# A change to a kernel

A Trainium2 kernel in Tile for eight cores. Each change is traced through the code before it is run; then its result is given, and at the end why.

## The inputs

From the reference program:

~~~python
D_MODEL = 1024
BATCH = 1
SEQ = 1024
DEPTH = 1
DN_HEADS = 8
DN_HEAD_DIM = 128
DN_WIDTH = DN_HEADS * DN_HEAD_DIM
CONV_K = 4
CHUNK = 64
S5_WIDTH = D_MODEL // 2
S5_GROUP = 16
S5_GROUPS = S5_WIDTH // S5_GROUP
S5_STATE = 64
EPS = 1e-6
IN_COLS = 4 * DN_WIDTH + 2 * DN_HEADS + 2 * S5_WIDTH + 2 * D_MODEL
kernel_name = 'hybrid_deltanet_s5_adaln_block'
_drawn_inputs = setup_float32
def setup_float32(seed: int = 0) -> dict:
    key = jax.random.key(0)
    ks = jax.random.split(key, 24)
    nrm = jax.random.normal
    L_, D_ = DEPTH, D_MODEL
    dt_dn = jnp.exp(jax.random.uniform(ks[4], (L_, DN_HEADS), minval=np.log(1e-3), maxval=np.log(1e-1)))
    lam_re = -0.5 + 0.01 * nrm(ks[8], (L_, S5_GROUPS, S5_STATE))
    lam_im = jnp.broadcast_to(np.pi * jnp.arange(S5_STATE, dtype=jnp.float32), (L_, S5_GROUPS, S5_STATE))
    return {
        'x': nrm(ks[0], (BATCH, SEQ, D_)),
        'c': nrm(ks[1], (BATCH, D_)),
        'w_ada': nrm(ks[2], (L_, D_, 3 * D_)) * (0.5 * D_ ** -0.5),
        'b_ada': 0.01 * nrm(ks[3], (L_, 3 * D_)),
        'w_in': nrm(ks[5], (L_, D_, IN_COLS)) * D_ ** -0.5,
        'dn_conv_w': nrm(ks[6], (L_, CONV_K, 3 * DN_WIDTH)) * CONV_K ** -0.5,
        'dn_a_log': jnp.log(jax.random.uniform(ks[7], (L_, DN_HEADS), minval=1.0, maxval=16.0)),
        'dn_dt_bias': dt_dn + jnp.log(-jnp.expm1(-dt_dn)),
        'dn_norm_w': 1.0 + 0.02 * nrm(ks[9], (L_, DN_HEAD_DIM)),
        'w_proj_a': nrm(ks[10], (L_, DN_WIDTH, D_)) * DN_WIDTH ** -0.5,
        's5_lambda_re': lam_re,
        's5_lambda_im': lam_im,
        's5_log_dt': jax.random.uniform(ks[11], (L_, S5_GROUPS), minval=np.log(1e-3), maxval=np.log(1e-1)),
        's5_b_re': nrm(ks[12], (L_, S5_GROUPS, S5_STATE, S5_GROUP)) * (2 * S5_GROUP) ** -0.5,
        's5_b_im': nrm(ks[13], (L_, S5_GROUPS, S5_STATE, S5_GROUP)) * (2 * S5_GROUP) ** -0.5,
        's5_c_re': nrm(ks[14], (L_, S5_GROUPS, S5_GROUP, S5_STATE)) * S5_STATE ** -0.5,
        's5_c_im': nrm(ks[15], (L_, S5_GROUPS, S5_GROUP, S5_STATE)) * S5_STATE ** -0.5,
        's5_d': nrm(ks[16], (L_, S5_WIDTH)),
        's5_glu_w': nrm(ks[17], (L_, S5_WIDTH, S5_WIDTH)) * S5_WIDTH ** -0.5,
        's5_glu_b': 0.01 * nrm(ks[18], (L_, S5_WIDTH)),
        'w_proj_b': nrm(ks[19], (L_, S5_WIDTH, D_)) * S5_WIDTH ** -0.5,
        'w_out': nrm(ks[20], (L_, D_, D_)) * D_ ** -0.5,
        'final_norm_w': 1.0 + 0.02 * nrm(ks[21], (D_,)),
    }
def setup_float32(seed=0):
    import zlib
    import numpy as np
    out = dict(_drawn_inputs(seed))
    spreads = {}
    factors = {'b_ada': 8.0,
     'dn_norm_w': 22.071,
     's5_lambda_re': 64.0,
     's5_lambda_im': 43.816,
     's5_log_dt': 54.088,
     's5_b_re': 54.088,
     's5_b_im': 62.424,
     's5_c_re': 54.032,
     's5_c_im': 60.472,
     's5_glu_b': 64.0,
     'final_norm_w': 7.864,
     's5_glu_w': 3.725}
    for name, (base, spread) in spreads.items():
        noise = np.random.default_rng([zlib.crc32(name.encode()), seed]).standard_normal(out[name].shape)
        drawn = base * np.exp(spread * noise) if base else spread * noise
        out[name] = __import__('jax').numpy.asarray(drawn.astype(out[name].dtype))
    for name, factor in factors.items():
        out[name] = (out[name] * factor).astype(out[name].dtype)
    return out
def setup_inputs():
    return {k: jnp.asarray(v).astype(jnp.bfloat16) for k, v in setup_float32(0).items()}
~~~

## The kernel

This version passes the check below. Parts that the changes do not touch are left out, as marked.

~~~python
import math
import numpy as np
import concourse.bass as bass
import concourse.tile as tile
from concourse import mybir
from concourse.libnrt import PhysicalAddress, get_dma_mask_from_physical, logical_to_physical_core_id
BF = mybir.dt.bfloat16
F32 = mybir.dt.float32
ALU = mybir.AluOpType
AF = mybir.ActivationFunctionType
# ... lines 11 to 17 stand in the diff
]
NWARM = 13
ENGINES = {mybir.EngineType.PE, mybir.EngineType.Activation, mybir.EngineType.DVE, mybir.EngineType.Pool}
ALL = ("core_a", "core_b", "hbm")
def input_shard_spec():
    return {
        "w_ada": (None, None, ALL),
        "b_ada": (None, ALL),
        "dn_a_log": (None, ALL),
        "dn_dt_bias": (None, ALL),
        "s5_lambda_re": (None, ALL, None),
        "s5_lambda_im": (None, ALL, None),
        "s5_log_dt": (None, ALL),
        "s5_b_re": (None, ALL, None, None),
        "s5_b_im": (None, ALL, None, None),
        "s5_c_re": (None, ALL, None, None),
        "s5_c_im": (None, ALL, None, None),
        "s5_d": (None, ALL),
    }
def _np_bf(a):
    import ml_dtypes
    return np.ascontiguousarray(a).astype(ml_dtypes.bfloat16)
def _consts():
    i = np.arange(128)
    ident = np.eye(128, dtype=np.float32)
    triu = (i[:, None] <= i[None, :]).astype(np.float32)
    masks = []
    for b in (1, 2, 4, 8, 16, 32, 64):
        j, c = i[:, None], i[None, :]
        blk = (j // (2 * b) == c // (2 * b)) & (j % (2 * b) < b) & (c % (2 * b) >= b)
        masks.append(ident - blk.astype(np.float32))
# ... lines 49 to 63 left out
def kernel(tc: tile.TileContext, ins: dict, outs: list) -> None:
# ... lines 65 to 72 left out
    V, S, G, T, SY = nc.vector, nc.scalar, nc.gpsimd, nc.tensor, nc.sync
    from contextlib import ExitStack
    with ExitStack() as es:
        sb_ = es.enter_context(tc.tile_pool(name="sb", bufs=1))
# ... lines 77 to 81 left out
            def tile(self, sh, dt, name):
                return sb_.tile(sh, dt, name=name, tag=share.get(name, name))
        sb = _Pool()
# ... lines 85 to 89 left out
        def ps(dt=F32, n=512):
            return pb.tile([128, n], dt, name="ps", tag="ps")
        def psa(dt=F32, n=512):
            return pa.tile([128, n], dt, name="psa", tag="psa")
        def psz(sh, dt=F32):
            return pz.tile(sh, dt, name="psz", tag="psz")
# ... lines 96 to 103 left out
        S.dma_start(out=cT[:], in_=ins["c"][0].rearrange("(p k) -> p k", p=128))
        wada = sb.tile([128, 8, 384], BF, name="wada")
        SY.dma_start(out=wada[:], in_=ins["w_ada"][0].rearrange("(p k) n -> p k n", p=128))
        bada = sb.tile([128, 3], BF, name="bada")
        S.dma_start(out=bada[:], in_=ins["b_ada"][0].rearrange("(j p) -> p j", p=128), allow_slow_non_contiguous=True)
        ca = sb.tile([128, 512], BF, name="ca")
        S.dma_start(out=ca[:], in_=ca_d[:, :])
        identb = ca[:, 0:128]
        S.preload_act_table_set("natural_log_exp_and_others")
        xt = sb.tile([128, 8, 1024], BF, name="xt")
        xv = ins["x"][0].rearrange("(a p) c -> p a c", p=128)
        for a in range(0, 8, 2):
            SY.dma_start(out=xt[:, a : a + 2, :], in_=xv[:, a : a + 2, :])
# ... lines 117 to 135 left out
        G.dma_start(out=LP[:, 0:64], in_=ins["s5_lambda_re"][0])
        G.dma_start(out=LP[:, 64:128], in_=ins["s5_lambda_im"][0])
        G.dma_start(out=LP[:, 144:145], in_=ins["s5_log_dt"][0].unsqueeze(1))
        G.dma_start(out=LP[:, 128:144], in_=ins["s5_d"][0].rearrange("(g i) -> g i", g=4))
        adb = sb.tile([128, 2], BF, name="adb")
        G.dma_start(out=adb[:, 0:1], in_=ins["dn_a_log"][0].partition_broadcast(128))
        G.dma_start(out=adb[:, 1:2], in_=ins["dn_dt_bias"][0].partition_broadcast(128))
# ... lines 143 to 164 left out
        G.memset(epsc[:], EPS)
        hpi = sb.tile([128, 1], F32, name="hpi")
        G.memset(hpi[:], 0.5 * math.pi)
        nhalf = s8("nhalf")
        G.memset(nhalf[:], -0.5)
# ... lines 170 to 179 left out
        psm = psz([128, 4])
        for j in range(3):
            for k in range(8):
                T.matmul(psm[:, j : j + 1], lhsT=wada[:, k, j * 128 : j * 128 + 128], rhs=cT[:, k : k + 1], start=k == 0, stop=k == 7)
        mymod = sb.tile([128, 3], F32, name="mymod")
        TT(out=mymod[:], in0=psm[:, 0:3], in1=bada[:], op=ALU.add)
        (recv,) = ccm.sems
        inc = ccm.remote_dma_broadcast_einops(mod[:], mymod[:], remote_sem=recv, repeat="R p f -> S p R f")
        ccm.wait_inc(recv, inc, acquire=[mod[:]])
# ... lines 189 to 191 left out
        warm = psz([128, 384])
        for i in range(NWARM):
            T.matmul(warm[:], lhsT=wada[:, 0, 0:128], rhs=wada[:, 1, :], start=True, stop=True)
        ss, rs = s8("ss"), s8("rs")
        dg = sb.tile([128, 8, 128], BF, name="dg")
        hT = sb.tile([128, 8, 1024], BF, name="hT")
        tp = {}
        def stat(a):
            junk = sb.tile([128, 1024], BF, name="junk%d" % (a % 2))
            if a % 2 == 0:
                S.activation(out=junk[:], in_=xt[:, a, :], func=AF.Square, accum_out=ss[:, a : a + 1])
            else:
                V.scalar_tensor_tensor(out=junk[:], in0=xt[:, a, :], scalar=1.0, in1=xt[:, a, :], op0=ALU.mult, op1=ALU.mult, accum_out=ss[:, a : a + 1])
        def rsd(hf, part):
            a4 = slice(hf * 4, hf * 4 + 4)
            if part:
                for b in range(hf * 4, hf * 4 + 4):
                    V.tensor_scalar(out=dg[:, b, :], in0=identb, scalar1=rs[:, b : b + 1], scalar2=None, op0=ALU.mult)
                return
            S.activation(out=rs[:, a4], in_=ss[:, a4], func=AF.Ln, scale=1.0 / 1024, bias=epsc[:])
            S.activation(out=rs[:, a4], in_=rs[:, a4], func=AF.Exp, scale=-0.5)
        def xtr(hf, k):
            p = tp[hf, k] = psa() if hf or k % 6 < 4 else ps()
            for a4 in range(4):
                a = hf * 4 + a4
                T.matmul(p[:, a4 * 128 : a4 * 128 + 128], lhsT=xt[:, a, k * 128 : k * 128 + 128], rhs=dg[:, a, :], start=True, stop=True)
        def xev(hf, k):
            o = hT[:, k, hf * 512 : hf * 512 + 512]
            p = tp.pop((hf, k))
            if k % 2 == 0:
                S.activation(out=o, in_=p[:], func=AF.Identity, scale=sc1[:, k : k + 1], bias=modf[:, k : k + 1])
            else:
                V.tensor_scalar(out=o, in0=p[:], scalar1=sc1[:, k : k + 1], scalar2=modf[:, k : k + 1], op0=ALU.mult, op1=ALU.add)
# ... lines 225 to 237 left out
        plp = psz([128, 4, 4])
        i4 = identb[0:4, 0:4]
        LX = sb.tile([4, 384], BF, name="LX")
        G.tensor_copy(out=LX[:, 0:256].rearrange("p (a e f) -> p a e f", a=2, e=2), in_=LP[:, 0:128].rearrange("p (a f) -> p a f", a=2).unsqueeze(2).to_broadcast([4, 2, 2, 64]))
        G.tensor_copy(out=LX[:, 256:384].rearrange("p (e f) -> p e f", e=8), in_=LP[:, 128:144].unsqueeze(1).to_broadcast([4, 8, 16]))
# ... lines 243 to 246 left out
        S.copy(out=pls[:], in_=plp[:])
        li, dcol = pls[:, 1, :], pls[:, 2, :]
        lr, dt_, lrdt, phi, phi8, hph = (st(n) for n in ("lr", "dt_", "lrdt", "phi", "phi8", "hph"))
        G.tensor_scalar(out=lr[:], in0=pls[:, 0, :], scalar1=-1e-4, scalar2=None, op0=ALU.min)
        S.activation(out=dt_[:], in_=pls[:, 3, :], func=AF.Exp)
        G.tensor_tensor(out=phi[:], in0=li, in1=dt_[:], op=ALU.mult)
        G.tensor_tensor(out=lrdt[:], in0=lr[:], in1=dt_[:], op=ALU.mult)
        G.tensor_scalar(out=phi[:], in0=phi[:], scalar1=1.0 / TWO_PI, scalar2=None, op0=ALU.mult)
        lp = st("lp", (128, 4, 16))
        G.tensor_tensor(out=lp[:], in0=lrdt[:].unsqueeze(2).to_broadcast([128, 4, 16]), in1=pw.unsqueeze(1).to_broadcast([128, 4, 16]), op=ALU.mult)
        def frac(dst, src, sh):
            r_ = sb.tile([128] + sh, F32, name="fr%d" % int(np.prod(sh)))
            G.tensor_scalar(out=r_[:], in0=src, scalar1=MAG, scalar2=-MAG, op0=ALU.add, op1=ALU.add)
            G.tensor_tensor(out=dst, in0=src, in1=r_[:], op=ALU.subtract)
        frac(phi[:], phi[:], [4])
        G.tensor_scalar(out=phi8[:], in0=phi[:], scalar1=8.0, scalar2=None, op0=ALU.mult)
        frac(phi8[:], phi8[:], [4])
        G.tensor_scalar(out=hph[:], in0=phi[:], scalar1=0.5, scalar2=None, op0=ALU.mult)
        ang = st("ang", (128, 4, 144))
        G.tensor_tensor(out=ang[:, :, 0:16], in0=phi[:].unsqueeze(2).to_broadcast([128, 4, 16]), in1=pw.unsqueeze(1).to_broadcast([128, 4, 16]), op=ALU.mult)
        G.tensor_tensor(out=ang[:, :, 16:144], in0=phi8[:].unsqueeze(2).to_broadcast([128, 4, 128]), in1=iota1.unsqueeze(1).to_broadcast([128, 4, 128]), op=ALU.mult)
        frac(ang[:], ang[:], [4, 144])
        V.tensor_scalar(out=sc1[:], in0=modf[:, 8:16], scalar1=1.0, scalar2=None, op0=ALU.add)
        xev(0, 0)
        xev(0, 1)
        rsd(1, 1)
        xtr(0, 6)
        xtr(0, 7)
        for k in range(2, 4):
            xev(0, k)
            xtr(1, k - 2)
        for k in range(4, 8):
            xev(0, k)
            if k >= 6:
                xtr(1, k - 4)
        for k in range(4):
            xev(1, k)
            xtr(1, k + 4)
        pu = [ps(), None]
        pk_ = [None, None]
        def pj(p, w, hf, m=128, mid=None):
            for k in range(8):
                T.matmul(p[0:m, :], lhsT=w[:, k, 0:m], rhs=hT[:, k, hf * 512 : hf * 512 + 512], start=k == 0, stop=k == 7)
                if k == 3 and mid:
                    mid()
        pj(pu[0], wub, 0, 80)
        for k in range(4, 8):
# ... lines 294 to 303 stand in the diff
        G.memset(cz[:, :, :, 0:1], 0.0)
        bas = sb.tile([80, 1024], F32, name="bas")
        uT = sb.tile([64, 8, 128], BF, name="uT")
        u_d = dr.tile([8, 16, 4, 128], BF, name="u_d")
        U = sb.tile([128, 4, 128], BF, name="U")
        def uev(hf, p):
            V.tensor_copy(out=bas[64:80, hf * 512 : hf * 512 + 512], in_=p[64:80, :])
            S.copy(out=uT[:, :, hf * 64 : hf * 64 + 64].rearrange("p s b -> p b s"), in_=p[0:64, :].rearrange("p (b s) -> p b s", s=8))
        B12 = st("B12", (128, 2, 4, 16))
        Ca = sb.tile([64, 2, 128], BF, name="Ca")
        C12 = sb.tile([128, 2, 4, 16], BF, name="C12")
        fab = st("fab", (128, 4, 144))
        V.tensor_copy(out=Ca[:, 0, 0:64], in_=Cn[:, 0, :])
        V.tensor_scalar(out=Ca[:, 0, 64:128], in0=Cn[:, 1, :], scalar1=-1.0, scalar2=None, op0=ALU.mult)
        V.tensor_scalar(out=Ca[:, 1, 0:64], in0=Cn[:, 1, :], scalar1=-1.0, scalar2=None, op0=ALU.mult)
        V.tensor_scalar(out=Ca[:, 1, 64:128], in0=Cn[:, 0, :], scalar1=-1.0, scalar2=None, op0=ALU.mult)
        triub = sb.tile([128, 128], BF, name="triub")
        V.tensor_copy(out=triub[:], in_=triuf)
        uev(0, pu[0])
        pcw = psz([128, 12], BF)
        T.transpose(pcw[:], cw12[:], identb[0:12, 0:12])
        cwf = sb.tile([128, 12], F32, name="cwf")
        V.tensor_copy(out=cwf[:], in_=pcw[:])
        pB = psz([128, 2, 64])
        selT, selB, selN = ca[0:64, 128:256], ca[0:64, 192:320], ca[0:64, 320:448]
        Bre, Bim = Bs[:, 0].rearrange("p g i -> p (g i)"), Bs[:, 1].rearrange("p g i -> p (g i)")
        T.matmul(pB[:, 0, :], lhsT=selT, rhs=Bre, start=True, stop=False)
        T.matmul(pB[:, 0, :], lhsT=selB, rhs=Bim, start=False, stop=True)
        T.matmul(pB[:, 1, :], lhsT=selN, rhs=Bim, start=True, stop=False)
        T.matmul(pB[:, 1, :], lhsT=selB, rhs=Bre, start=False, stop=True)
        order = {"q": 0, "k": 1, "v": 2}
        cdg = sb.tile([128, 3, 4, 128], BF, name="cdg")
        def mkdiag(eng, b):
            for j in range(4):
                eng.tensor_scalar(out=cdg[:, b, j, :], in0=identb, scalar1=cwf[:, 3 * j + b : 3 * j + b + 1], scalar2=None, op0=ALU.mult)
        mkdiag(V, 1)
        S.copy(out=B12[:].rearrange("p a g i -> p a (g i)"), in_=pB[:])
        V.scalar_tensor_tensor(out=fab[:], in0=ang[:], scalar=-1.0, in1=ang[:], op0=ALU.mult, op1=ALU.max)
        pu[1] = ps()
# ... lines 343 to 345 left out
        def zinit(L):
            for g in range(2):
                G.tensor_copy(out=Zl[L][g][:], in_=identb.unsqueeze(1).to_broadcast([128, 4, 128]))
# ... lines 349 to 354 left out
        G.tensor_copy(out=hown[:], in_=hT[:, :, bass.ds(pid * 128, 128)])
        dgg = sb.tile([128, 8, 128], BF, name="dgg")
        for k in range(8):
            G.tensor_scalar(out=dgg[:, k, :], in0=identb, scalar1=modf[:, 16 + k : 17 + k], scalar2=0.5, op0=ALU.mult, op1=ALU.mult)
        wgb = sb.tile([128, 8, 1024], BF, name="wgb")
        for k in range(0, 8, 4):
            SY.dma_start(out=wgb[:, k : k + 4, :], in_=winv[:, k : k + 4, 6160:7184])
        wzb = sb.tile([128, 8, 512], BF, name="wzb")
        SY.dma_start(out=wzb[:], in_=winv[:, :, 4624:5136])
        glw = sb.tile([128, 4, 512], BF, name="glw")
        SY.dma_start(out=glw[:], in_=ins["s5_glu_w"][0].rearrange("(k p) c -> p k c", p=128))
        wpb = sb.tile([128, 4, 1024], BF, name="wpb")
        SY.dma_start(out=wpb[:], in_=ins["w_proj_b"][0].rearrange("(k p) c -> p k c", p=128))
        xo = sb.tile([128, 1024], BF, name="xo")
        SY.dma_start(out=xo[:], in_=ins["x"][0, bass.ds(pid * 128, 128), :])
        fnw = sb.tile([128, 1024], BF, name="fnw")
        SY.dma_start(out=fnw[:], in_=ins["final_norm_w"][:].partition_broadcast(128))
# ... lines 372 to 378 left out
        def hproj(w, hf, cell):
            cell.append(ps())
            for k in range(8):
                T.matmul(cell[0][:], lhsT=w[:, k, :], rhs=hT[:, k, hf * 512 : hf * 512 + 512], start=k == 0, stop=k == 7)
                if k == 3:
                    yield 1
        def gen_pre(nm):
            for hf in range(2):
                c_ = []
                yield from hproj(win[nm], hf, c_)
                yield 2
                S.copy(out=pre[nm][:, 3 + hf * 512 : 515 + hf * 512], in_=c_[0][:])
                yield 0
        def gen_conv(nm):
            for hf in range(2):
                p = conv(nm, hf, ps)
                yield 2
                silu(nm, hf, p)
                yield 0
# ... lines 398 to 405 left out
        def gen_kt():
            pk = psz([128, 1024], BF)
            for c in range(8):
                T.transpose(pk[:, c * 128 : c * 128 + 128], kr[:, c * 128 : c * 128 + 128], identb)
            yield
            for c in range(4):
                S.activation(out=KA[0][:, c, 0:128], in_=pk[:, c * 128 : c * 128 + 128], func=AF.Identity, scale=kds[:, c : c + 1])
            yield
            for c in range(4, 8):
                S.activation(out=KA[1][:, c - 4, 0:128], in_=pk[:, c * 128 : c * 128 + 128], func=AF.Identity, scale=kds[:, c : c + 1])
            yield
            for c in range(8):
                S.activation(out=Kb[:, c, :], in_=pk[:, c * 128 : c * 128 + 128], func=AF.Identity, scale=kbs[:, c : c + 1])
                if c == 3:
                    yield
        def gen_dt():
            for g in range(2):
                p = psz([128, 512])
                for c4 in range(4):
                    T.matmul(p[:, c4 * 128 : c4 * 128 + 128], lhsT=DD[:, g * 4 + c4, :], rhs=identb, start=True, stop=False)
                    T.matmul(p[:, c4 * 128 : c4 * 128 + 128], lhsT=identb, rhs=identb, start=False, stop=True)
                yield
                S.copy(out=DT[:, g * 4 : g * 4 + 4, :].rearrange("p c d -> p (c d)"), in_=p[:])
        def gen_kq():
            for g in range(2):
                p = psz([128, 512])
# ... lines 432 to 434 left out
                yield
                TT(out=KA[g][:, :, 128:256], in0=r3(p), in1=DT[:, g * 4 : g * 4 + 4, :], op=ALU.mult)
        def gen_qn():
            S.activation(out=sqq[:], in_=qr[:], func=AF.Square)
            TT(out=qd[:], in0=qr[:], in1=EB[:], op=ALU.mult)
            yield
        def gen_qn2():
            psq = psz([128, 8])
            for c in range(8):
                T.matmul(psq[:, c : c + 1], lhsT=sqq[:, c * 128 : c * 128 + 128], rhs=ones[:, 0:1], start=True, stop=True)
            V.tensor_scalar(out=eq[:], in0=psq[:], scalar1=EPS, scalar2=128.0 * EPS, op0=ALU.add, op1=ALU.mult)
            yield
        def gen_vt():
            pv = psz([128, 1024], BF)
            for c in range(8):
                T.transpose(pv[:, c * 128 : c * 128 + 128], act["v"][:, c * 128 : c * 128 + 128], identb)
            yield
            for c in range(4):
                S.activation(out=Vb[:, c, :], in_=pv[:, c * 128 : c * 128 + 128], func=AF.Identity, scale=rk[:, c : c + 1])
            TT(out=Vb[:, 4:8, :], in0=pv[:, 512:1024].rearrange("p (c d) -> p c d", c=4), in1=rk[:, 4:8].unsqueeze(2).to_broadcast([128, 4, 128]), op=ALU.mult)
        def gen_z():
            for hf in range(2):
                c_ = []
                yield from hproj(win["z"], hf, c_)
                yield 2
                S.activation(out=zs[:, hf * 512 : hf * 512 + 512], in_=c_[0][:], func=AF.Silu)
                yield 0
# ... lines 462 to 464 left out
        def gen_gate(n):
            p = ps()
            for m in range(4):
                for k in range(8):
                    w_ = wga[n][:, k, m * 128 : m * 128 + 128] if n < 2 else wgb[:, k, n % 2 * 512 + m * 128 : n % 2 * 512 + m * 128 + 128]
                    T.matmul(p[:, m * 128 : m * 128 + 128], lhsT=w_, rhs=hown[:, k, :], start=k == 0, stop=k == 7)
                if m % 2:
                    yield 2 if m == 3 else 1
            S.activation(out=tg[:, n * 512 : n * 512 + 512], in_=p[:], func=AF.Tanh, scale=0.5)
        def gen_zb():
            p = ps()
            for m in range(4):
                for k in range(8):
                    T.matmul(p[:, m * 128 : m * 128 + 128], lhsT=wzb[:, k, m * 128 : m * 128 + 128], rhs=hown[:, k, :], start=k == 0, stop=k == 7)
                if m % 2:
                    yield 2 if m == 3 else 1
            S.activation(out=zb[:].rearrange("p m t -> p (m t)"), in_=p[:], func=AF.Silu)
        def gen_gB():
            for hf in range(2):
                p = ps()
                for r in range(4):
                    T.matmul(p[:, r * 128 : r * 128 + 128], lhsT=ones[:], rhs=dgg[:, hf * 4 + r, :], start=True, stop=True)
                if hf:
                    yield 2
                S.copy(out=gB[:, hf * 512 : hf * 512 + 512], in_=p[:])
        wts = {}
        def gen_wo():
            wts["wo"] = [sb.tile([128, 8, 512], BF, name="wo%d" % i) for i in range(2)]
            for i in range(2):
                SY.dma_start(out=wts["wo"][i][:], in_=ins["w_out"][0].rearrange("(k p) c -> p k c", p=128)[:, :, 512 * i : 512 * i + 512])
            return
            yield
        def gen_wpa():
            wts["wpa"] = sb.tile([128, 8, 1024], BF, name="wpa")
            for k in range(0, 8, 4):
                SY.dma_start(out=wts["wpa"][:, k : k + 4, :], in_=ins["w_proj_a"][0].rearrange("(k p) c -> p k c", p=128)[:, k : k + 4, :])
            return
            yield
# ... lines 503 to 512 left out
        def F(n=1):
# ... lines 514 to 525 left out
        pba = psz([128, 8, 16])
# ... lines 527 to 529 left out
        pk_[0] = ps()
        pj(pk_[0], win["k"], 0, 128, mid)
        pk_[1] = ps()
# ... lines 533 to 537 left out
        V.tensor_copy(out=dtf[:], in_=adb[:, 1:2])
        av, ax, g_ = s8("av"), s8("ax"), s8("g_")
        V.tensor_scalar(out=av[:], in0=ba[:, 1, :], scalar1=dtf[:, 0:1], scalar2=None, op0=ALU.add)
        V.scalar_tensor_tensor(out=ax[:], in0=av[:], scalar=-1.0, in1=av[:], op0=ALU.mult, op1=ALU.max)
        nea = sb.tile([128, 1], F32, name="nea")
        S.activation(out=nea[:], in_=adb[:, 0:1], func=AF.Exp)
        S.activation(out=ax[:], in_=ax[:], func=AF.Exp, scale=-1.0)
        S.activation(out=ax[:], in_=ax[:], func=AF.Ln, bias=1.0)
        V.scalar_tensor_tensor(out=g_[:], in0=av[:], scalar=0.0, in1=ax[:], op0=ALU.max, op1=ALU.add)
        V.tensor_scalar(out=g_[:], in0=g_[:], scalar1=nea[:, 0:1], scalar2=-1.0, op0=ALU.mult, op1=ALU.mult)
        ghl = sb.tile([128, 2, 8], BF, name="ghl")
        V.tensor_copy(out=ghl[:, 0, :], in_=g_[:])
        TT(out=ghl[:, 1, :], in0=g_[:], in1=ghl[:, 0, :], op=ALU.subtract)
        S.copy(out=pre["k"][:, 3:515], in_=pk_[0][:])
        S.copy(out=pre["k"][:, 515:1027], in_=pk_[1][:])
        pc = psz([128, 2, 64], BF)
        for i in range(2):
            T.transpose(pc[:, i, :], Ca[:, i, :], identb[0:64, 0:64])
        V.tensor_copy(out=C12[:], in_=pc[:].rearrange("p a (g o) -> p a g o", g=4))
        fq += [gen_pre("q")]
        pgc = psz([128, 2, 8])
# ... lines 559 to 561 left out
        V.tensor_copy(out=gg[:, 0:2, :], in_=pgc[:])
# ... lines 563 to 565 left out
        S.activation(out=eg[:], in_=gg[:], func=AF.Exp)
# ... lines 567 to 572 left out
        for hf in range(2):
            p = psa()
# ... lines 575 to 579 left out
        pck = [conv("k", hf, psa) for hf in range(2)]
        for hf in range(2):
            S.activation(out=EB[:, hf * 512 : hf * 512 + 512], in_=pgB[hf][:], func=AF.Exp)
        for hf in range(2):
            p = pgB[hf]
            for c4 in range(4):
                c = hf * 4 + c4
                V.scalar_tensor_tensor(out=dD[:, hf, c4 * 128 : c4 * 128 + 128], in0=p[:, c4 * 128 : c4 * 128 + 128], scalar=gc[:, c : c + 1], in1=mskD, op0=ALU.subtract, op1=ALU.add)
            S.activation(out=DD[:, hf * 4 : hf * 4 + 4, :].rearrange("p c d -> p (c d)"), in_=dD[:, hf, :], func=AF.Exp, scale=-1.0)
# ... lines 589 to 591 left out
        for g in range(4):
            V.tensor_scalar(out=ddg[:, g, :], in0=identb, scalar1=dcol[:, g : g + 1], scalar2=None, op0=ALU.mult)
        S.preload_act_table_set("silu_and_others")
        beta = s8("beta")
        S.activation(out=beta[:], in_=ba[:, 0, :], func=AF.Tanh, scale=0.5)
        for hf in range(2):
            silu("k", hf, pck[hf])
        kr, qr = act["k"], act["q"]
        F(3)
        th2 = st("th2")
        S.activation(out=th2[:], in_=lrdt[:], func=AF.Tanh, scale=0.5)
        V.tensor_scalar(out=beta[:], in0=beta[:], scalar1=0.5, scalar2=0.5, op0=ALU.mult, op1=ALU.add)
# ... lines 604 to 616 left out
        for g in range(2):
            h5 = slice(g * 512, g * 512 + 512)
            TT(out=sqk[:, h5], in0=kr[:, h5], in1=kr[:, h5], op=ALU.mult)
            p = psa()
# ... lines 621 to 624 left out
            if g == 0:
                S.activation(out=tab[:, 0], in_=ang[:, :, 0:16], func=AF.Sin, scale=TWO_PI)
                S.activation(out=tab[:, 1], in_=fab[:, :, 0:16], func=AF.Sin, scale=-TWO_PI, bias=hpi[:])
                S.activation(out=shp[:], in_=hph[:], func=AF.Sin, scale=TWO_PI)
        pss = psz([128, 8])
# ... lines 630 to 633 left out
        F(2)
        V.tensor_scalar(out=ssk[:], in0=pss[:], scalar1=EPS, scalar2=None, op0=ALU.add)
        V.reciprocal(out=rk2[:], in_=ssk[:])
        G.tensor_tensor(out=rk[:], in0=ssk[:], in1=nhalf[:], op=ALU.pow)
        G.tensor_tensor(out=rk[:], in0=rk[:], in1=beta[:], op=ALU.mult)
# ... lines 639 to 641 left out
        for g in range(2):
# ... lines 643 to 645 left out
            TT(out=Tm[g][:], in0=Tm[g][:], in1=b4(identb), op=ALU.add)
            TT(out=X[g][:], in0=Tm[g][:], in1=b4(m1T), op=ALU.mult)
            p = psa()
            for c4 in range(4):
                T.matmul(p[:, c4 * 128 : c4 * 128 + 128], lhsT=Tm[g][:, c4, :], rhs=identb, start=True, stop=True)
# ... lines 651 to 653 left out
            F(1)
# ... lines 655 to 671 left out
        G.tensor_scalar(out=t1[:], in0=th2[:], scalar1=-1.0, scalar2=1.0, op0=ALU.mult, op1=ALU.add)
        GT(out=t1[:], in0=t1[:], in1=nones[:], op=ALU.pow)
        G.tensor_scalar(out=em1[:], in0=th2[:], scalar1=2.0, scalar2=None, op0=ALU.mult)
        G.tensor_tensor(out=em1[:], in0=em1[:], in1=t1[:], op=ALU.mult)
        GT(out=t2[:], in0=em1[:], in1=tab[:, 1, :, 8], op=ALU.mult)
        GT(out=t3[:], in0=shp[:], in1=shp[:], op=ALU.mult)
        G.tensor_scalar(out=abm[:], in0=t3[:], scalar1=-2.0, scalar2=None, op0=ALU.mult)
        G.tensor_tensor(out=abm[:], in0=abm[:], in1=t2[:], op=ALU.add)
        GT(out=t1[:], in0=lr[:], in1=lr[:], op=ALU.mult)
        GT(out=t2[:], in0=li, in1=li, op=ALU.mult)
        GT(out=den[:], in0=t1[:], in1=t2[:], op=ALU.add)
        GT(out=den[:], in0=den[:], in1=nones[:], op=ALU.pow)
# ... lines 684 to 686 left out
        GT(out=t1[:], in0=t1[:], in1=t2[:], op=ALU.add)
# ... lines 688 to 699 left out
        GT(out=fai[:], in0=u1[:], in1=u2[:], op=ALU.add)
        FA = lambda t: t[:].unsqueeze(3).to_broadcast(sh4)
        BB = lambda i: B12[:, i].unsqueeze(2).to_broadcast(sh4)
        CB = lambda i: C12[:, i].unsqueeze(2).to_broadcast(sh4)
        AB = lambda t: t[:, :, 8:16].unsqueeze(3).to_broadcast(sh4)
        GT(out=w1[:], in0=FA(far), in1=BB(0), op=ALU.mult)
        GT(out=w2[:], in0=FA(fai), in1=BB(1), op=ALU.mult)
        GT(out=Grev[:, :, 0:8, :], in0=w1[:], in1=w2[:], op=ALU.add)
        GT(out=w1[:], in0=CB(0), in1=AB(ar), op=ALU.mult)
        GT(out=w2[:], in0=CB(1), in1=AB(ai), op=ALU.mult)
        GT(out=CL[:, 0], in0=w1[:], in1=w2[:], op=ALU.add)
        def gen_s5d():
            S.activation(out=ctab[:], in_=fab[:, :, 16:144], func=AF.Sin, scale=-TWO_PI, bias=hpi[:])
            S.activation(out=stab[:], in_=ang[:, :, 16:144], func=AF.Sin, scale=TWO_PI)
            yield
            TT(out=w3[:], in0=FA(fai), in1=BB(0), op=ALU.mult)
            yield
            TT(out=w4[:], in0=FA(far), in1=BB(1), op=ALU.mult)
            yield
            TT(out=G2[:], in0=w3[:], in1=w4[:], op=ALU.subtract)
            yield
            TT(out=w3[:], in0=CB(1), in1=AB(ar), op=ALU.mult)
            yield
            TT(out=w4[:], in0=CB(0), in1=AB(ai), op=ALU.mult)
            GT(out=CL[:, 1], in0=w3[:], in1=w4[:], op=ALU.subtract)
        dq = [gen_s5d()]
        def D(n=1):
            while n > 0 and dq:
                try:
                    next(dq[0])
                    n -= 1
                except StopIteration:
                    dq.pop(0)
# ... lines 733 to 739 stand in the diff
            pw_ = psz([128, 1024], BF)
            for g in range(4):
                T.transpose(pw_[:, g * 128 : g * 128 + 128], Grev[:, g, 0:8, :].rearrange("p a b -> p (a b)"), identb)
                T.transpose(pw_[:, 512 + g * 128 : 640 + g * 128], G2[:, g].rearrange("p a b -> p (a b)"), identb)
            S.copy(out=WB[:].rearrange("p a g d -> p (a g d)"), in_=pw_[:])
            pt8 = psz([128, 512])
            for g in range(4):
                T.matmul(pt8[:, g * 128 : g * 128 + 128], lhsT=ddg[:, g, :], rhs=identb, start=True, stop=False)
                for t in range(8):
                    T.matmul(pt8[:, g * 128 + t * 16 : g * 128 + t * 16 + 16], lhsT=Grev[:, g, 7 - t : 15 - t, :].rearrange("p a b -> p (a b)"), rhs=C12[:, 0, g, :], start=False, stop=t == 7)
            yield
            S.copy(out=T8[:].rearrange("p g d -> p (g d)"), in_=pt8[:])
            pv1 = psz([128, 512])
            for g in range(4):
                T.matmul(pv1[:, g * 128 : g * 128 + 128], lhsT=WB[:, 0, g, :], rhs=U[:, g, :], start=True, stop=True)
            yield
            TT(out=wv[:], in0=g3(pv1), in1=ctab[:], op=ALU.mult)
            pv2 = psz([128, 512])
            for g in range(4):
                T.matmul(pv2[:, g * 128 : g * 128 + 128], lhsT=WB[:, 1, g, :], rhs=U[:, g, :], start=True, stop=True)
            yield
            TT(out=wv2[:], in0=g3(pv2), in1=stab[:], op=ALU.mult)
            GT(out=wv[:], in0=wv[:], in1=wv2[:], op=ALU.add)
            yield
            for g in range(4):
                V.tensor_tensor_scan(out=zz[:, g, :], data0=mg[:, g, 15:16].to_broadcast([128, 128]), data1=wv[:, g, :], initial=0.0, op0=ALU.mult, op1=ALU.add)
            yield
            TT(out=cz[:, 0, :, 1:129], in0=zz[:], in1=ctab[:], op=ALU.mult)
            GT(out=cz[:, 1, :, 1:129], in0=zz[:], in1=stab[:], op=ALU.mult)
            yield
            py = psz([128, 512])
            for g in range(4):
                o = py[:, g * 128 : g * 128 + 128]
                T.matmul(o, lhsT=T8[:, g, :], rhs=U[:, g, :], start=True, stop=False)
                T.matmul(o, lhsT=CL[:, 0, g].rearrange("p a b -> p (a b)"), rhs=cz[:, 0, g, 0:128], start=False, stop=False)
                T.matmul(o, lhsT=CL[:, 1, g].rearrange("p a b -> p (a b)"), rhs=cz[:, 1, g, 0:128], start=False, stop=True)
            yield
            S.copy(out=yc[:], in_=py[:])
            S.activation(out=f3(ya), in_=py[:], func=AF.Square)
            yield
            V.tensor_scalar(out=f3(ya), in0=f3(ya), scalar1=0.044715, scalar2=1.0, op0=ALU.mult, op1=ALU.add)
            GT(out=f3(ya), in0=f3(ya), in1=yc[:], op=ALU.mult)
            yield
            S.activation(out=f3(ya), in_=f3(ya), func=AF.Tanh, scale=math.sqrt(2.0 / math.pi))
            yield
# ... lines 785 to 798 stand in the diff
                if mq and next(mq[0], 1) == 1:
                    mq.pop()
        fq += [gen_z(), gen_wpa(), gen_gB(), gen_gate(0), gen_gate(1), gen_wo(), gen_gate(2), gen_gate(3), gen_zb()]
        slots = {(1, 0): "FK", (1, 1): "FKD", (2, 0): "FK", (2, 1): "FDK", (3, 0): "FDK", (3, 1): "FKD", (4, 0): "FDK", (4, 1): "FKD", (5, 0): "FM", (5, 1): "EM", (6, 0): "M", (6, 1): "M"}
        def slot(L, h):
            for ch in slots[L, h]:
                {"K": K, "D": D, "M": M, "F": F, "E": lambda n: E()}[ch](1)
        for L in range(1, 7):
            b = 1 << L
            n = 64 // b
            def half(t, e):
                return t.rearrange("p c (n t b) -> p c n t b", t=2, b=b)[:, :, :, e, :]
            def half1(t, e):
                return t.rearrange("p (n t b) -> p n t b", t=2, b=b)[:, :, e, :]
            p1, p2 = [], []
            for g in range(2):
                p = psa(F32, 256)
                for c in range(4):
                    T.matmul(p[:, c * 64 : c * 64 + 64], lhsT=Tm[g][:, c, :], rhs=half1(XT[g][:, c, :], 1), start=True, stop=True)
                TT(out=half(Zl[L][g][:], 1), in0=p[:].rearrange("p (c n b) -> p c n b", c=4, b=b), in1=half1(lev[L], 1).unsqueeze(1).to_broadcast([128, 4, n, b]), op=ALU.mult)
            slot(L, 0)
            for g in range(2):
                Z = Zl[L][g]
                if L < 6:
                    pt = psa(F32, 256)
                    for c in range(4):
                        T.matmul(pt[:, c * 64 : c * 64 + 64], lhsT=X[g][:, c, :], rhs=half1(Z[:, c, :], 1), start=True, stop=True)
                    V.tensor_copy(out=half(XT[g][:], 1), in_=pt[:].rearrange("p (c n b) -> p c n b", c=4, b=b))
                p = psa(F32, 256)
                for c in range(4):
                    T.matmul(p[:, c * 64 : c * 64 + 64], lhsT=Z[:, c, :], rhs=half1(X[g][:, c, :], 0), start=True, stop=True)
                S.copy(out=half(X[g][:], 0), in_=p[:].rearrange("p (c n b) -> p c n b", c=4, b=b))
# ... lines 831 to 836 left out
        def PH1(c2):
            g, q2 = c2 // 2, c2 % 2 * 2
            p = psa()
            for i in range(2):
                T.matmul(p[:, i * 256 : i * 256 + 256], lhsT=X[g][:, q2 + i, :], rhs=KA[g][:, q2 + i, :], start=True, stop=True)
            (V.tensor_copy if c2 % 2 == 0 else S.copy)(out=PH[g][:, q2 : q2 + 2, :].rearrange("p c d -> p (c d)"), in_=p[:])
        def NR1(c2):
            g, q2 = c2 // 2, c2 % 2 * 2
            p = psa()
# ... lines 846 to 852 left out
        F(1)
        NR1(0)
        M(1)
        NR1(1)
        F(1)
        M(1)
        nwf = sb.tile([128, 1], F32, name="nwf")
        V.tensor_copy(out=nwf[:], in_=nw[:])
        glh = sb.tile([128, 4], F32, name="glh")
        V.tensor_scalar(out=glh[:], in0=glb[:], scalar1=0.5, scalar2=None, op0=ALU.mult)
        Sb = sb.tile([128, 8, 128], BF, name="Sb")
        Sf = [sb.tile([128, 128], F32, name="Sf%d" % i) for i in range(2)]
        sso, rr = s8("sso"), s8("rr")
        ozT = sb.tile([128, 1024], BF, name="ozT")
        po_, ots = {}, {}
        def SC(c):
            g, c4 = c // 4, c % 4
            p = psz([128, 128])
            T.matmul(p[:], lhsT=PH[g][:, c4, 0:128], rhs=Vb[:, c, :], start=True, stop=c == 0)
            if c > 0:
                T.matmul(p[:], lhsT=NT[:, c, :], rhs=Sb[:, c, :], start=False, stop=True)
                V.scalar_tensor_tensor(out=Sb[:, c + 1, :], in0=Sf[c % 2][:], scalar=egl[:, c : c + 1], in1=p[:], op0=ALU.mult, op1=ALU.add)
                V.scalar_tensor_tensor(out=Sf[(c + 1) % 2][:], in0=Sf[c % 2][:], scalar=egl[:, c : c + 1], in1=p[:], op0=ALU.mult, op1=ALU.add)
            else:
                V.tensor_copy(out=Sb[:, 1, :], in_=p[:])
                V.tensor_copy(out=Sf[1][:], in_=p[:])
        def O1(c):
            g, c4 = c // 4, c % 4
            po = po_[c] = psa(F32, 128)
            T.matmul(po[:], lhsT=PH[g][:, c4, 128:256], rhs=Vb[:, c, :], start=True, stop=c == 0)
            if c > 0:
                T.matmul(po[:], lhsT=R_[:, c, :], rhs=Sb[:, c, :], start=False, stop=True)
            sq = wk.tile([128, 128], BF, name="osq", tag="osq")
            S.activation(out=sq[:], in_=po[:], func=AF.Square, accum_out=sso[:, c : c + 1])
        def O1b(c):
            V.tensor_scalar(out=rr[:, c : c + 1], in0=sso[:, c : c + 1], scalar1=1.0 / 128, scalar2=eq[:, c : c + 1], op0=ALU.mult, op1=ALU.add)
            G.tensor_tensor(out=rr[:, c : c + 1], in0=rr[:, c : c + 1], in1=nhalf[:, c : c + 1], op=ALU.pow)
        def O2(c):
            ot = ots[c] = wk.tile([128, 128], BF, name="ot", tag="ot", bufs=3)
            S.activation(out=ot[:], in_=po_[c][:], func=AF.Identity, scale=rr[:, c : c + 1])
        def O3(c):
            pt = psa(BF, 128)
# ... lines 895 to 901 stand in the diff
        for c in range(8):
            if c < 7:
                SC(c)
            if c == 0:
                NR1(2)
                NR1(3)
            if c >= 2:
# ... lines 909 to 955 stand in the diff
            sl = slice(n * 512, n * 512 + 512)
            p = psa()
            for m in range(4):
                for h in range(8):
                    T.matmul(p[:, m * 128 : m * 128 + 128], lhsT=wpa[:, h, n * 512 + m * 128 : n * 512 + m * 128 + 128], rhs=ozr[:, h, :], start=h == 0, stop=h == 7)
            V.scalar_tensor_tensor(out=mB[:, sl], in0=tg[:, sl], scalar=1.0, in1=p[:], op0=ALU.add, op1=ALU.mult)
        def yB(n):
            sl = slice(n * 512, n * 512 + 512)
            p = psa()
            for m in range(4):
                for k in range(4):
                    T.matmul(p[:, m * 128 : m * 128 + 128], lhsT=wpb[:, k, n * 512 + m * 128 : n * 512 + m * 128 + 128], rhs=yz[:, k, :], start=k == 0, stop=k == 3)
            t_ = sb.tile([128, 512], F32, name="mt%d" % n)
            V.scalar_tensor_tensor(out=t_[:], in0=tg[:, 1024 + n * 512 : 1536 + n * 512], scalar=1.0, in1=p[:], op0=ALU.add, op1=ALU.mult)
            TT(out=mrg[:, n * 4 : n * 4 + 4, :].rearrange("p m t -> p (m t)"), in0=t_[:], in1=mB[:, sl], op=ALU.add)
        yA(0)
        wsc(1, 0)
        yB(0)
# ... lines 974 to 999 stand in the diff
        W = 1024 // NP
        with tc.collective(replica_groups=RG, shared_outs=[every[:]], sems=NP) as cc:
            for arm in tc.SwitchCoreId([mybir.EngineType.Pool, mybir.EngineType.SP], n=256):
                r = arm.logical % 8
                phys = [logical_to_physical_core_id(arm.logical - r + i, arm.node_id_4, trn_type="TRN2") for i in range(8)]
                masks = [get_dma_mask_from_physical(p_, phys[0]) for p_ in phys]
                dst = PhysicalAddress.from_phys(phys[0], node_id=arm.node_id_4)
                if r:
                    for i in range(NP):
                        w = slice(i * W, i * W + W)
                        cc.remote_dma(every[:, r, w], yo[:, w], remote_sem=cc.sems[i], pid=dst.pnc, routing_id=dst.rid, dma_engine_mask=masks[r])
                else:
                    cc.wait_entry_barrier(synchronizes=[every[:]])
                    for i in range(NP):
                        w = slice(i * W, i * W + W)
                        cc.wait_inc(cc.sems[i], sum(bin(m).count("1") for m in masks[1:]), acquire=[every[:, 1:8, w]])
                    for i in range(2):
                        w = slice(i * 512, i * 512 + 512)
                        SY.dma_start(out=out[0][0:128, w], in_=yo[:, w])
                    for i in range(NP):
                        w = slice(i * W, i * W + W)
                        SY.dma_start(out=out[0].rearrange("(r p) c -> p r c", p=128)[:, 1:8, w], in_=every[:, 1:8, w])
~~~

## The check

Each version is built for the chip and then run in the instruction-level simulator with its race detector on. The run must end, and the outputs must be finite and agree with the reference within bounds. A version can fail by a data race, a semaphore race, a deadlock, NaN or inf, wrong values, a read of memory that it has not written, or a refusal by the build. The simulator fills memory that was never written with NaN and refuses most reads of bytes that still belong to an earlier tile. Tile gives a tile its slot at its first write; tiles of one tag take their slots in the order in which the code first writes them, while other ready work may be reordered; a deadlock over slots is found when the kernel is built. The race detector takes semaphore waits and drains, with what follows from them, as order. Queue order serves between TensorE's matmuls and transposes, except in the row-tile case below; on another engine it does not order a compute instruction's write after an earlier compute instruction's read, whatever the distance. It also counts as data races, when nothing orders them, two engines on one PSUM bank and 32-partition quadrant, reads included; two matmuls from different row tiles of one tiling mode into one bank and quadrant; and two Pool instructions in which different Q7 cores both read or both write the same 16 partitions, the cores being counted from each operand's start partition. A wait on an engine's compute instruction covers its earlier compute instructions. Most reads of SBUF or PSUM bytes last written under another tensor's name are refused, padding included.

## Change 1, to the kernel above

~~~diff
--- before.py
+++ after.py
@@ -11,7 +11,7 @@
 EPS = 1e-6
 RG = [list(range(8))]
 SHARE = [
-    ("xt", "wgb"), ("wga0", "wo0"), ("wga1", "wo1"), ("hT", "wpa", "every"), ("wada", "wzb"),
+    ("xt", "wgb", "qf"), ("wga0", "wo0"), ("wga1", "wo1"), ("hT", "wpa", "every"), ("wada", "wzb"),
     ("ang", "PH0", "mB"), ("tab", "PH1"), ("fr576", "fab"), ("w1", "NT"), ("w2", "R_"), ("w3", "Sb"), ("w4", "ozT"),
     ("dD", "gB"), ("pre_k", "wv", "mrg"), ("pre_q", "wv2", "mT"), ("pre_v", "zz", "yo"), ("dg", "ya"), ("cdg", "yc"),
     ("win_k", "gys"), ("win_q", "gyr"), ("win_v", "ozr"), ("sq_k", "sq_q"), ("cg", "gy"), ("wub", "yz"), ("uT", "gy8"), ("junk0", "zs"), ("junk1", "Vb"), ("DD", "mt0"), ("EB", "mt1"),
@@ -294,10 +294,10 @@
             xev(1, k)
         mg = st("mg", (128, 4, 16))
         S.activation(out=mg[:], in_=lp[:], func=AF.Exp)
-        E_ = sb.tile([128, 8, 176], BF, name="E_")
+        E_ = sb.tile([128, 4, 176], BF, name="E_")
         G.memset(E_[:], 0.0)
-        for c0 in (48, 112):
-            G.tensor_copy(out=E_[:, :, c0 : c0 + 16], in_=identb.rearrange("p (t o) -> p t o", t=8))
+        for e in range(2):
+            G.tensor_copy(out=E_[:, :, 48 + 64 * e : 64 + 64 * e], in_=identb.rearrange("p (t e o) -> p t e o", t=4, e=2)[:, :, e, :])
         Grev = sb.tile([128, 4, 15, 16], BF, name="Grev")
         G.memset(Grev[:, :, 8:15, :], 0.0)
         cz = sb.tile([128, 2, 4, 129], BF, name="cz")
@@ -733,7 +733,7 @@
         wv, wv2, zz, ya = (st(n, (128, 4, 128)) for n in ("wv", "wv2", "zz", "ya"))
         yc = sb.tile([128, 512], F32, name="yc")
         gy = sb.tile([128, 4, 128], BF, name="gy")
-        gys = sb.tile([128, 8, 128], BF, name="gys")
+        gys = sb.tile([128, 8, 64], BF, name="gys")
         g3 = lambda p: p[:].rearrange("p (g b) -> p g b", g=4)
         f3 = lambda t: t[:].rearrange("p g b -> p (g b)")
         def gen_s5m():
@@ -785,14 +785,13 @@
             V.tensor_scalar(out=f3(ya), in0=f3(ya), scalar1=0.5, scalar2=0.5, op0=ALU.mult, op1=ALU.add)
             TT(out=f3(gy), in0=f3(ya), in1=yc[:], op=ALU.mult)
             yield
-            gv = gys[:].rearrange("p a b -> p (a b)").rearrange("p (b s) -> p s b", s=8)
-            for h in range(2):
-                pg = psz([128, 512])
-                for t in range(4 * h, 4 * h + 4):
-                    for g in range(4):
-                        T.matmul(pg[:, t % 4 * 128 : t % 4 * 128 + 128], lhsT=E_[:, t, 48 - 16 * g : 176 - 16 * g], rhs=gy[:, g, :], start=g == 0, stop=g == 3)
-                (S.copy if h == 0 else V.tensor_copy)(out=gv[:, 4 * h : 4 * h + 4, :], in_=pg[:].rearrange("p (s b) -> p s b", s=4))
-                yield
+            gv = gys[:].rearrange("p a b -> p (a b)").rearrange("p (b t) -> p t b", t=4)
+            pg = psz([128, 512])
+            for t in range(4):
+                for g in range(4):
+                    T.matmul(pg[:, t * 128 : t * 128 + 128], lhsT=E_[:, t, 48 - 16 * g : 176 - 16 * g], rhs=gy[:, g, :], start=g == 0, stop=g == 3)
+            V.tensor_copy(out=gv, in_=pg[:].rearrange("p (t b) -> p t b", t=4))
+            yield
         mq = [gen_s5m()]
         def M(n=1):
             for _ in range(n):
@@ -895,7 +894,7 @@
             T.transpose(pt[:], ots[c][:], identb)
             V.scalar_tensor_tensor(out=ozT[:, c * 128 : c * 128 + 128], in0=pt[:], scalar=nwf[:, 0:1], in1=zs[:, c * 128 : c * 128 + 128], op0=ALU.mult, op1=ALU.mult)
         ozr = sb.tile([128, 8, 128], BF, name="ozr")
-        gyr = sb.tile([128, 8, 128], BF, name="gyr")
+        gyr = sb.tile([128, 8, 64], BF, name="gyr")
         xst = ExitStack()
         ccx = xst.enter_context(tc.collective(replica_groups=RG, shared_outs=[gyr[:], ozr[:]], sems=2))
         gy_in, oz_in = ccx.sems
@@ -909,47 +908,56 @@
                 O2(c - 2)
             if c >= 3:
                 O3(c - 3)
+            if c == 6:
+                M(99)
+                inc0 = ccx.remote_dma_broadcast_einops(gyr[:], gys[:], remote_sem=gy_in, rearrange="R P S F -> S P R F")
             O1(c)
             E()
             O1b(c)
             F(1)
             M(2 if c == 1 else 1)
-        M(99)
-        inc0 = ccx.remote_dma_broadcast_einops(gyr[:], gys[:], remote_sem=gy_in, rearrange="R P S F -> S P R F")
+        ccx.wait_inc(gy_in, inc0, acquire=[gyr[:]])
         O2(6)
+        gy8 = sb.tile([128, 4, 128], BF, name="gy8")
+        gyv = gy8[:].rearrange("p m (b s) -> p s m b", s=2)
+        for e in range(2):
+            for sx in range(2):
+                V.tensor_copy(out=gyv[64 * e : 64 * e + 64, sx], in_=gyr[64 * sx : 64 * sx + 64].rearrange("p (m e) b -> p e m b", e=2)[:, e])
+        pgl = ps()
+        def glu(m):
+            for k in range(4):
+                T.matmul(pgl[:, m * 128 : m * 128 + 128], lhsT=glw[:, k, m * 128 : m * 128 + 128], rhs=gy8[:, k, :], start=k == 0, stop=k == 3)
         O3(5)
         O2(7)
+        glu(0)
         O3(6)
+        glu(1)
         O3(7)
         inc1 = ccx.remote_dma_broadcast_einops(ozr[:], ozT[:].rearrange("p (s f) -> p s f", s=8), remote_sem=oz_in, rearrange="R P S F -> S P R F")
-        ccx.wait_inc(gy_in, inc0, acquire=[gyr[:]])
+        glu(2)
+        glu(3)
+        sg = sb.tile([128, 4, 128], BF, name="sg")
+        for m in range(4):
+            S.activation(out=sg[:, m, :], in_=pgl[:, m * 128 : m * 128 + 128], func=AF.Tanh, scale=0.5, bias=glh[:, m : m + 1])
         ccx.wait_inc(oz_in, inc1, acquire=[ozr[:]])
         xst.close()
         F(99)
+        S.preload_act_table_set("natural_log_exp_and_others")
         wo, wpa = wts["wo"], wts["wpa"]
         def wsc(i, k, tt=TT):
             tt(out=wo[i][:, k : k + 4, :], in0=wo[i][:, k : k + 4, :], in1=gB[:, 512 * i : 512 * i + 512].unsqueeze(1).to_broadcast([128, 4, 512]), op=ALU.mult)
         wsc(1, 4, G.tensor_tensor)
-        gy8 = sb.tile([128, 4, 128], BF, name="gy8")
-        gyr4 = gyr[:].rearrange("p (m e) t -> p m e t", e=2)
-        for e in range(2):
-            V.tensor_copy(out=gy8[64 * e : 64 * e + 64], in_=gyr4[64 * e : 64 * e + 64, :, e, :])
-        p = ps()
-        for m in range(4):
-            for k in range(4):
-                T.matmul(p[:, m * 128 : m * 128 + 128], lhsT=glw[:, k, m * 128 : m * 128 + 128], rhs=gy8[:, k, :], start=k == 0, stop=k == 3)
-        sg = sb.tile([128, 4, 128], BF, name="sg")
-        for m in range(4):
-            S.activation(out=sg[:, m, :], in_=p[:, m * 128 : m * 128 + 128], func=AF.Tanh, scale=0.5, bias=glh[:, m : m + 1])
         gz = sb.tile([128, 4, 128], BF, name="gz")
         V.tensor_tensor(out=gz[:], in0=gy8[:], in1=zb[:], op=ALU.mult)
         wsc(0, 0)
         V.tensor_scalar(out=sg[:], in0=sg[:], scalar1=0.5, scalar2=0.5, op0=ALU.mult, op1=ALU.add)
         yz = sb.tile([128, 4, 128], BF, name="yz")
         V.tensor_tensor(out=yz[:], in0=gz[:], in1=sg[:], op=ALU.mult)
-        px = [None, None]
+        px = [None, None, None]
         px[0] = ps()
         T.matmul(px[0][:], lhsT=identb, rhs=xo[:, 0:512], start=True, stop=False)
+        px[1] = ps(F32, 256)
+        T.matmul(px[1][:], lhsT=identb, rhs=xo[:, 512:768], start=True, stop=False)
         mrg = sb.tile([128, 8, 128], BF, name="mrg")
         mB = sb.tile([128, 1024], F32, name="mB")
         def yA(n):
@@ -974,26 +982,34 @@
         yA(1)
         wsc(0, 4)
         yB(1)
-        px[1] = ps()
-        T.matmul(px[1][:], lhsT=identb, rhs=xo[:, 512:1024], start=True, stop=False)
-        s2 = sb.tile([128, 3], F32, name="s2")
+        px[2] = psa(F32, 256)
+        T.matmul(px[2][:], lhsT=identb, rhs=xo[:, 768:1024], start=True, stop=False)
+        pxs = [(0, slice(0, 512)), (1, slice(0, 256)), (1, slice(256, 512))]
+        cols = [slice(0, 512), slice(512, 768), slice(768, 1024)]
+        s2 = sb.tile([128, 4], F32, name="s2")
         jk = wk.tile([128, 1024], BF, name="junk2", tag="junk2", bufs=1)
-        for n in range(2):
-            for k in range(4):
-                T.matmul(px[n][:], lhsT=mrg[:, k, :], rhs=wo[n][:, k, :], start=False, stop=False)
-        for n in range(2):
-            for k in range(4, 8):
-                T.matmul(px[n][:], lhsT=mrg[:, k, :], rhs=wo[n][:, k, :], start=False, stop=k == 7)
-        S.activation(out=jk[:, 0:512], in_=px[0][:], func=AF.Square, scale=1.0 / 32, accum_out=s2[:, 0:1])
-        V.tensor_scalar(out=s2[:, 0:1], in0=s2[:, 0:1], scalar1=EPS, scalar2=None, op0=ALU.add)
-        S.activation(out=jk[:, 512:1024], in_=px[1][:], func=AF.Square, scale=1.0 / 32, accum_out=s2[:, 1:2])
-        rf = sb.tile([128, 1], F32, name="rf")
-        V.tensor_tensor(out=rf[:], in0=s2[:, 0:1], in1=s2[:, 1:2], op=ALU.add)
-        G.tensor_tensor(out=rf[:], in0=rf[:], in1=nhalf[:, 0:1], op=ALU.pow)
+        qf = sb.tile([128, 1024], F32, name="qf")
+        for hf in range(2):
+            for n in range(3):
+                i, w = pxs[n]
+                for k in range(4 * hf, 4 * hf + 4):
+                    T.matmul(px[n][:], lhsT=mrg[:, k, :], rhs=wo[i][:, k, w], start=False, stop=k == 7)
+        for n in range(3):
+            S.activation(out=jk[:, cols[n]], in_=px[n][:], func=AF.Square, scale=1.0 / 32, accum_out=s2[:, n : n + 1])
+        V.scalar_tensor_tensor(out=qf[:, cols[0]], in0=px[0][:], scalar=1.0, in1=fnw[:, cols[0]], op0=ALU.mult, op1=ALU.mult)
+        V.tensor_scalar(out=s2[:, 3:4], in0=s2[:, 0:1], scalar1=s2[:, 1:2], scalar2=EPS, op0=ALU.add, op1=ALU.add)
+        for n in (1, 2):
+            V.scalar_tensor_tensor(out=qf[:, cols[n]], in0=px[n][:], scalar=1.0, in1=fnw[:, cols[n]], op0=ALU.mult, op1=ALU.mult)
+        rf = sb.tile([128, 2], F32, name="rf")
+        S.activation(out=rf[:, 0:1], in_=s2[:, 2:3], func=AF.Ln, bias=s2[:, 3:4])
+        S.activation(out=rf[:, 1:2], in_=rf[:, 0:1], func=AF.Exp, scale=-0.5)
         yo = sb.tile([128, 1024], BF, name="yo")
         for n in range(4):
             sl = slice(n * 256, n * 256 + 256)
-            V.scalar_tensor_tensor(out=yo[:, sl], in0=px[n // 2][:, n % 2 * 256 : n % 2 * 256 + 256], scalar=rf[:, 0:1], in1=fnw[:, sl], op0=ALU.mult, op1=ALU.mult)
+            if n % 2 == 0:
+                V.tensor_scalar(out=yo[:, sl], in0=qf[:, sl], scalar1=rf[:, 1:2], scalar2=None, op0=ALU.mult)
+            else:
+                S.activation(out=yo[:, sl], in_=qf[:, sl], func=AF.Identity, scale=rf[:, 1:2])
         every = sb.tile([128, 8, 1024], BF, name="every")
         ms.close()
         NP = 4
~~~

### Trace

1. The hunks, in order.
   - `SHARE`: `qf` joins the tag of `xt` and `wgb`.
   - `E_`: 8 slabs become 4, and the two identity blocks now differ by `e`.
   - `gys`: [128,8,128] becomes [128,8,64].
   - `gen_s5m` tail: one `psz` tile of 4 steps replaces two, with one yield fewer.
   - `gyr`: [128,8,64].
   - Loop and after: `M(99)` and the gy send move to c == 6. The gy wait moves before `O2(6)`, and the `gy8` copies, `glu` matmuls (`pgl` on tag `ps`) and `sg` move before the oz wait. A table preload is added, and `px` becomes three tiles.
   - Output: `px[2]` takes tag `psa`. `s2` gets 4 columns and `rf` 2, `qf` is new, the Pool pow becomes Ln/Exp, and `yo` is split over two engines.

2. Does `E_` select the right rows? The source `"p (t e o) -> p t e o"` has column 32t+16e+o, so `E_[p,t,48+64e+o]` is 1 where p = 16(2t+e)+o. The window `48 - 16 * g : 176 - 16 * g` maps that to output row 64e+16g+o. For g=0 the window is 48..176 and for g=3 it is 0..128, both inside 176. For t=0, g=3, e=1, column 112+o gives row 112+o. Over four g with `start=g == 0, stop=g == 3`, row 64e+ch holds channel ch at step 2t+e. Rows not selected get zeros added, so all 128 rows are complete.

3. Does the token order survive? `gv` puts (b,t) at flat index f = 4b+t, and the token is 8b+2t+e = 2f+e. Destination a takes f = 64a..64a+63, which is tokens 128a..128a+127 with parity e. The evacuation writes 4·128 = 512 elements, exactly 8·64. After exchange, `gyr[64*sx+ch, r, f']` is core r's channel ch at local token 2f'+sx. `gyv` sends (m, b, s) to column 2b+s; the copy reads r = 2m+e at rows 64sx and writes rows 64e. So `gy8[64e+ch, m, 2b+sx]` is channel 128m+64e+ch, the layout that the old `gy8` had. The four copies (e,sx) cover every element once, so nothing stale from `uT` in that tag is read.

4. Is a copy from partition 64 to 0 legal? It has one input and 64 partitions starting at 0 or 64. The Trainium skill's Vector engine page tracks the input start quadrant and output start quadrant separately; a mismatch with the previous instruction only holds the start. Its hang needs an instruction with two SBUF tensor inputs, and these copies have one. Both patterns step later dims inside the row.

5. Can the earlier exchange deadlock or race? Each core sends gy at c=6, waits gy after the loop, then sends oz and waits oz. No core's gy send depends on another core's gy or oz arrival, so no cycle forms. `gy_in` and `oz_in` are separate, and `inc0` is defined before its wait. `M(99)` runs the generator to its last write of `gys` before the send; later `M(1)` calls find `mq` empty through `if mq and`. `gyr` is read only after `acquire=[gyr[:]]` and before `xst.close()`.

6. Does `M(99)` between `SC(6)` and `O1(6)` tie up `psz`? `SC(6)` finishes its readers of p before it returns. The generator reads each tile before the next-but-one first write: `pt8` is copied before `pv1` is written, `pv1` consumed before `pv2`. The tail now opens just `pg`, read at once by a VectorE copy. No new simultaneous holder appears.

7. Can `pgl` block tag `ps`? The bufs line is left out, but in the passing kernel above `px[0]` and `px[1]` are already open together on this tag, so at least two slots exist. At the loop's end `gen_zb` may hold one slot part way; `pgl` takes another and is fully read by `sg` before `F(99)`. `F(99)` finishes `gen_zb` in the slot that it holds. Afterwards `px[0]` and `px[1]` hold two, and no later `ps()` exists. `px[2]` comes after the `psa` tiles of `yB(1)`, whose readers precede it. That count closes.

8. Does `start=True` in `glu(m)` destroy earlier columns? It clears bits of the bank, not data, and glu(m-1) has ended with `stop=k == 3`. Interleaved `O3` transposes write `psa`, another bank. `px[0..2]` are three tiles, so their open accumulation groups lie in separate banks, each with one opening `start=True`.

9. Are weight columns right? n=1 uses `wo[1][:, k, 0:256]` with `xo[:, 512:768]`, n=2 uses 256:512 with 768:1024. All four `wsc` calls precede them in code. k runs 0..3 then 4..7 for each n, with stop only at 7.

10. Do ScalarE's Square and VectorE's `qf` read collide on a `px` bank? Both read `px[0][:]` with no data dependence. The Tile context serializes any same-bank pair of two engines within a tensor, so the semaphore exists. Each `qf` instruction has one PSUM input, and `fnw` is in SBUF.

11. Is the norm intact? Squares with scale 1/32 give s2_0, s2_1, s2_2 as parts of the mean. `s2[:, 3:4]` = s2_0 + s2_1 + EPS, one pointer and one immediate, a mix that `O1b` already uses. Ln(s2_2 + s2_3), then Exp(-0.5·) gives the inverse root. The argument is positive. All four columns are written before being read, and `rf[:, 1:2]` is float32 as a scale.

12. Is the table set safe? The preload stands after `F(99)` and `sg`; afterwards only Square, Ln, Exp and Identity run on ScalarE. A load is placed before an activation that needs one, should order shift.

13. Is `qf` safe in the `xt` slot? It needs 4 KiB against 16 KiB. `wgb`'s last readers, gates 2 and 3, end in the loop, and release orders the first write. Columns 0:512, 512:768, 768:1024 are all written before the four `yo` slices read them. `yo`'s slices are disjoint across the two engines, and the final sends depend on both.

14. Shared tags otherwise shrink: `gys`, `gyr` and `E_` are smaller, and `gy8` still follows `uT`, long consumed. `every` is unchanged. The Pool pow's removal takes only its own dependencies with it.

15. No fault was found. The riskiest new access is the interleaved `gyr` to `gy8` copy across partition halves, closed by the index match of step 3; next is the double PSUM read, closed by same-bank serialization. What remains is unseen builder limits on the smaller exchange. The forecast is a pass.

Verdict before the run: it passes the check (chance of passing: 85 in 100).

### Result

The version passed the check.

## Why change 1 passed

A near version read memory that it had not written, or went out of bounds:

~~~text
concourse.bass_interp.WorkerFailure: Worker process crashed during simulation: 1 (exit code 1), 3 (exit code 1), 4 (exit code 1), 5 (exit code 1), 6 (exit code 1), 7 (exit code 1)
Worker 1 raised RuntimeError: Attempt to read data for sbuf tensor gys_854 (id: 173) accessed memory that's potentially conflicting with
- win_k_143 (line 83, id: 14)
(The other workers' errors are in this exception's `raised`, and on stderr.)
~~~

From that version to this one:

~~~diff
--- before.py
+++ after.py
@@ -911,5 +911,5 @@
             if c == 6:
                 M(99)
-            inc0 = ccx.remote_dma_broadcast_einops(gyr[:], gys[:], remote_sem=gy_in, rearrange="R P S F -> S P R F")
+                inc0 = ccx.remote_dma_broadcast_einops(gyr[:], gys[:], remote_sem=gy_in, rearrange="R P S F -> S P R F")
             O1(c)
             E()
~~~

The fragile place is when `gys` is sent, because the send moved from after the loop into it. `gys` is first written by `V.tensor_copy(out=gv, ...)`, the last work of `gen_s5m`, and `SHARE` pairs it with `win_k` on one tag.

Here both `M(99)` and the send stand under `if c == 6:`. `M(99)` runs out whatever is left of the generator, so the write is traced first and the one broadcast depends on it.

In the near version the send stood outside the `if`, so it was issued on all eight trips, beginning at c = 0. The generator has 12 yields and `gys` is written in the 12th call. The `slots` table and the two printed `M(1)` lines give six `M` calls before the loop, if the left-out lines call `slot(L, 1)` and make no other; each trip's own `M` call follows the send. Whatever that count, the sends at c = 6 and c = 7 come after the write, so the refused read belongs to the send of an earlier trip, made while the bytes were last written as `win_k`. The message names exactly that pair, `gys_854` against `win_k_143`, though not the trip. The rule that most reads of SBUF or PSUM bytes last written under another tensor's name are refused comes from the check, and the message shows it applied.

On the receiving side, `ccx.wait_inc(gy_in, inc0, acquire=[gyr[:]])` makes the later `gy8` copies wait for the count, holding no engine.

On a chip. No chip run of this version is shown, and a pass in the simulator leaves that open.

The trace in hindsight. The forecast was right. Step 5 decided it, seeing that after `M(99)` the last write of `gys` is traced before the send at c = 6. By the count above, the `M` call of c = 4 already makes that write, so `M(99)` may find nothing left to run; steps 5 and 6 did not count this.

Step 5 is loose in "waits gy after the loop, then sends oz": `wait_inc` itself only declares the count, and later accesses to `gyr`, here the `gy8` copies, wait.

Step 14 is false in "Shared tags otherwise shrink". `E_` is in no `SHARE` entry, and the `gys` and `gyr` slots are sized to the largest tile of their tags, which include `win_k` and `win_q`; only the two tiles halve, each from 2048 to 1024 bytes per partition.

Steps 6 and 7 leaned on left-out pool and `F` lines, and "long consumed" for `uT` on left-out readers. The pass settles these, and step 15's builder doubt, for the check only.

To carry over. When a send is moved into a loop, check which trips issue it and whether the source tile's first write, often inside a generator, is traced before the first of them, above all when its tag is shared with an earlier tile.
